# A change to a kernel

A Trainium2 kernel in raw Bass. Each change is traced through the code before it is run; then its result is given, and at the end why.

## The inputs

From the reference program:

~~~python
D_MODEL = 1024
BATCH = 1
SEQ = 256
DEPTH = 2
MLA_HEADS = 8
MLA_NOPE = 64
MLA_ROPE = 32
MLA_V = 64
Q_LORA = 384
KV_LORA = 256
DSA_HEADS = 8
DSA_HEAD_DIM = 64
IDX_HEADS = 8
IDX_DIM = 32
TOPK_MAX = 256
D_FF = 2816
N_EXPERTS = 8
TOP_K = 2
D_FF_EXPERT = 3584
ROPE_THETA = 10000.0
Q_BLOCK = 128
NORM_EPS = 1e-5
MAX_POS_OFFSET = 1024
ALPHA = (2 * DEPTH) ** 0.25
BETA = (8 * DEPTH) ** -0.25
N_DENSE = (DEPTH + 1) // 2
N_MOE = DEPTH // 2
IN_SIZES = (
    Q_LORA,
    KV_LORA,
    MLA_ROPE,
    DSA_HEADS * DSA_HEAD_DIM,
    DSA_HEADS * DSA_HEAD_DIM,
    DSA_HEADS * DSA_HEAD_DIM,
    IDX_HEADS * IDX_DIM,
    IDX_DIM,
    IDX_HEADS,
    2 * D_MODEL,
)
D_IN = sum(IN_SIZES)
kernel_name = "hybrid_mla_dsa_deepnorm_moe"
_drawn_inputs = setup_inputs
def setup_inputs(seed: int = 0) -> dict:
    key = jax.random.key(seed)
    ks = jax.random.split(key, 24)
    def nrm(k, shape, fan_in, s=1.0):
        return jax.random.normal(k, shape, jnp.float32) * (s * fan_in ** -0.5)
    def gain(k, shape):
        return 1.0 + 0.01 * jax.random.normal(k, shape, jnp.float32)
    x = jax.random.normal(ks[0], (BATCH, SEQ, D_MODEL), jnp.float32)
    offset = jax.random.randint(ks[1], (BATCH, 1), 0, MAX_POS_OFFSET, dtype=jnp.int32)
    positions = offset + jnp.arange(SEQ, dtype=jnp.int32)[None, :]
    return {
        "x": x,
        "positions": positions,
        "w_in": nrm(ks[2], (DEPTH, D_MODEL, D_IN), D_MODEL),
        "mla_q_norm": gain(ks[3], (DEPTH, Q_LORA)),
        "w_uq": nrm(ks[4], (DEPTH, Q_LORA, MLA_HEADS * (MLA_NOPE + MLA_ROPE)), Q_LORA),
        "mla_kv_norm": gain(ks[5], (DEPTH, KV_LORA)),
        "w_ukv": nrm(ks[6], (DEPTH, KV_LORA, MLA_HEADS * (MLA_NOPE + MLA_V)), KV_LORA),
        "w_o_mla": nrm(ks[7], (DEPTH, MLA_HEADS * MLA_V, D_MODEL), MLA_HEADS * MLA_V, BETA),
        "w_o_dsa": nrm(ks[8], (DEPTH, DSA_HEADS * DSA_HEAD_DIM, D_MODEL), DSA_HEADS * DSA_HEAD_DIM, BETA),
        "w_out": nrm(ks[9], (DEPTH, D_MODEL, D_MODEL), D_MODEL, BETA),
        "ln1_g": gain(ks[10], (DEPTH, D_MODEL)),
        "ln1_b": 0.01 * jax.random.normal(ks[11], (DEPTH, D_MODEL), jnp.float32),
        "ln2_g": gain(ks[12], (DEPTH, D_MODEL)),
        "ln2_b": 0.01 * jax.random.normal(ks[13], (DEPTH, D_MODEL), jnp.float32),
        "dense_w1": nrm(ks[14], (N_DENSE, D_MODEL, D_FF), D_MODEL),
        "dense_w3": nrm(ks[15], (N_DENSE, D_MODEL, D_FF), D_MODEL),
        "dense_w2": nrm(ks[16], (N_DENSE, D_FF, D_MODEL), D_FF, BETA),
        "moe_router": nrm(ks[17], (N_MOE, D_MODEL, N_EXPERTS), D_MODEL),
        "moe_w1": nrm(ks[18], (N_MOE, N_EXPERTS, D_MODEL, D_FF_EXPERT), D_MODEL),
        "moe_w3": nrm(ks[19], (N_MOE, N_EXPERTS, D_MODEL, D_FF_EXPERT), D_MODEL),
        "moe_w2": nrm(ks[20], (N_MOE, N_EXPERTS, D_FF_EXPERT, D_MODEL), D_FF_EXPERT, BETA),
    }
def setup_inputs(seed=0):
    import zlib
    import numpy as np
    out = dict(_drawn_inputs(seed))
    spreads = {}
    factors = {'mla_q_norm': 8.0, 'mla_kv_norm': 8.0, 'ln1_g': 2.971, 'ln2_g': 2.952, 'ln2_b': 3.467}
    for name, (base, spread) in spreads.items():
        noise = np.random.default_rng([zlib.crc32(name.encode()), seed]).standard_normal(out[name].shape)
        drawn = base * np.exp(spread * noise) if base else spread * noise
        out[name] = __import__('jax').numpy.asarray(drawn.astype(out[name].dtype))
    for name, factor in factors.items():
        out[name] = (out[name] * factor).astype(out[name].dtype)
    return out
~~~

## The kernel

This version passes the check below. Parts that the changes do not touch are left out, as marked.

~~~python
from contextlib import ExitStack
import concourse.bass as bass
from concourse import mybir
ALU = mybir.AluOpType
ACT = mybir.ActivationFunctionType
F32 = mybir.dt.float32
F32R = mybir.dt.float32r
I32 = mybir.dt.int32
AX_X = mybir.AxisListType.X
P = 128
D = 1024
SEQ = 256
T = SEQ // P
DEPTH = 2
KD = D // P
HEADS = 8
# ... lines 17 to 23 left out
EXPERTS = 8
D_FFE = 3584
EPS = 1e-5
ALPHA = (2 * DEPTH) ** 0.25
# ... lines 28 to 40 left out
W = 512
STARTS = sorted(range(0, D_IN, W), key=lambda c: not c <= C_IQ < c + W)
CHUNKS = [(c, min(W, D_IN - c)) for c in STARTS]
NCH = len(CHUNKS)
assert STARTS[0] + W >= C_GA
def chunks_to(col):
    return 1 + sum(c < col for c in STARTS[1:])
DENSE = [(0, D_FF % W)] + [(c, W) for c in range(D_FF % W, D_FF, W)]
NG = D_FFE // W
# ... lines 50 to 63 left out
UNIT = 4 * W
RAW = 7
SPLIT = 3
HEAD, REST = 0, 1
DG = len(DENSE)
PER_DENSE = 6 * DG
def ffn_units(groups):
    units = []
    for g in range(groups):
        units += [("w1", g, 0), ("w1", g, 1), ("w3", g, 0), ("w3", g, 1)]
        if g:
            units += [("w2", g - 1, 0), ("w2", g - 1, 1)]
    return units + [("w2", groups - 1, 0), ("w2", groups - 1, 1)]
def mixer_units(l):
    return ([("in", l, c, k) for c in range(NCH) for k in range(2)] + [("uq", l, 0), ("uq", l, 1), ("ukv", l)]
            + [(w, l, h) for h in range(2) for w in ("oa", "ob")] + [("out", l, h, k) for k in range(2) for h in range(2)])
MIXER = len(mixer_units(0))
LAYER = MIXER + PER_DENSE
STREAM = mixer_units(0) + ffn_units(DG) + mixer_units(1)
JOB = ffn_units(NG)
# ... lines 84 to 89 stand in the diff
    def short(v):
        return float((np.float32(v).view(np.uint32) & np.uint32(0xFFFFC000)).view(np.float32))
    hi = short(TWO_PI)
    mid = short(TWO_PI - hi)
    return hi, mid, TWO_PI - hi - mid
def build(nc, a, out):
    ctx = ExitStack()
    with ctx:
        def sb(name, shape, dt=F32):
            return ctx.enter_context(nc.sbuf_tensor(name, shape, dt))
        def sem(name):
            return ctx.enter_context(nc.semaphore(name))
        where = [(nc.sbuf_base + 63) // 64 * 64]
        def region(size):
            where[0] += size
            return where[0] - size
        def put(name, shape, at, dt=F32):
            return nc.alloc_sbuf_tensor_at(name, shape, dt, offset=at)
        def fixed(name, shape, dt=F32):
            size = 4
# ... lines 110 to 112 left out
        raw = fixed("raw", [P, RAW, UNIT])
        split = fixed("split", [P, SPLIT, 2, UNIT], F32R)
# ... lines 115 to 119 left out
        proj = put("proj", [P, T, D_IN], r_proj)
        r_att = region((2 * 5 * SEQ + 2 * W) * 4)
        cT = put("cT", [P, 2, 5, SEQ], r_att, F32R)
        ropeA = put("ropeA", [P, W], r_att + 2 * 5 * SEQ * 4)
        ropeB = put("ropeB", [P, W], r_att + (2 * 5 * SEQ + W) * 4)
        NSM, NPT = 4, 3
        sm = put("sm", [P, NSM, 384], r_att)
        pT = put("pT", [P, NPT, 384], r_att + NSM * 384 * 4)
        junk = put("junk", [P, Q_LORA], r_att)
        trig = put("trig", [P, T, 2 * NF], r_att + 4096)
        turns = put("turns", [P, T, 2 * NF], r_att + 5120)
        invf = put("invf", [P, NF], r_att + 6144)
        posi = put("posi", [P, T], r_att + 6400, I32)
        posf = put("posf", [P, T], r_att + 6432)
        r_km = region(T * HEADS * QK * 4)
        km = put("km", [P, T, HEADS * QK], r_km)
        r_vm = region(T * HEADS * VDIM * 4)
        vm = put("vm", [P, T, HEADS * VDIM], r_vm)
        r_qT = region(HEADS * SEQ * 4)
        r_kT = region(HEADS * SEQ * 4)
# ... lines 140 to 145 stand in the diff
        dT = put("dT", [P, 2, 4, SEQ], r_dT)
        qTd, kTd = dT[:, 0], dT[:, 1]
        iT = dT[:, 0, 0:3, :]
        causal = fixed("causal", [P, T, SEQ])
        select = fixed("select", [P, T, SEQ])
        score = fixed("score", [P, T, SEQ])
        o_tok = [[proj[:, t, C_DQ + m * W:C_DQ + (m + 1) * W] for t in range(T)] for m in range(2)]
        silu = put("silu", [P, T, W], r_proj)
        hid = put("hid", [P, T, W], r_proj + 4096)
        hT = put("hT", [P, 2, 4, SEQ], r_proj + 8192, F32R)
        xeT = put("xeT", [P, 2, KD, CAP], r_proj + 16384, F32R)
        y = put("y", [P, T, D], r_proj + 24576)
        hT_odd = put("hT_odd", [P, 2, 4, SEQ], r_proj + 16384, F32R)
        oe = put("oe", [P, D], r_dT)
        pick = put("pick", [P, T, CAP], r_km)
        comb_at = put("comb_at", [P, T, CAP], r_km + 1024)
        combT = put("combT", [P, SEQ], r_km + 2048)
        slot_no = put("slot_no", [P, 2 * CAP], r_km + 3072)
        before = put("before", [P, P], r_km + 4096)
        ones = put("ones", [P, P], r_km + 4608)
        wr = put("wr", [P, KD * EXPERTS], r_km + 5120)
        wrs = put("wrs", [P, 2, KD * EXPERTS], r_km + 5376, F32R)
        logitsT = put("logitsT", [EXPERTS, SEQ], r_vm + 1024)
        small = put("small", [P, 192], r_vm)
        rt = small[:, 0:160].rearrange("p (t n) -> p t n", t=T)
        r_list, r_top, r_keys = rt[:, :, 0:16], rt[:, :, 16:24], rt[:, :, 24:32]
        r_sel, r_exp, r_comb, r_pos = (rt[:, :, 32 + 8 * i:40 + 8 * i] for i in range(4))
        r_one = rt[:, :, 72:76]
        cur = small[:, 160:164]
        ident = fixed("ident", [P, P])
        rope32 = fixed("rope32", [P, T, 2, ROPE])
        rope64 = fixed("rope64", [P, T, 2, DH])
        gcol = fixed("gcol", [P, DEPTH, 5])
        expo = fixed("expo", [P, 1])
        stat = fixed("stat", [P, T, 2, 6])
        mv = fixed("mv", [P, T, 2])
        rstd = fixed("rstd", [P, T, 2])
        rms = fixed("rms", [P, T, 4])
        top8 = fixed("top8", [P, T, 8])
        mx = fixed("mx", [P, 16, T])
        den = fixed("den", [P, 16, T])
        rden = fixed("rden", [P, T, HEADS])
        flags = fixed("flags", [1, 64])
        jobs = fixed("jobs", [1, 32], I32)
# ... lines 190 to 195 stand in the diff
        c_rest, o_rest, m_rest, x_rest, h_rest, gat_rest, wr_ready = (
            sem(n) for n in ("latents_rest", "heads_rest", "merged_rest", "x_rest", "hidden_rest", "gathered_rest", "router_split"))
        consts = sem("consts_ready")
        sin_in, trig_done, tables = sem("sin_in_ready"), sem("trig_done"), sem("rope_tables_ready")
        proj_mm, proj_ev = sem("proj_mm"), sem("proj_evacuated")
        idx_roped, dsa_roped, kr_roped, qm_roped = (sem(n) for n in ("idx_roped", "dsa_roped", "kr_roped", "qm_roped"))
        idx_tr, idx_ev, dots_mm, relu_ev, scored, selected = (
            sem(n) for n in ("idx_turned", "idx_evacuated", "dots_mm", "relu_ready", "head_scored", "keys_selected"))
        sq_done, ms_ready, rms_ready, lat_norm, c_tr, c_ev = (
            sem(n) for n in ("squares_summed", "mean_square_ready", "rms_ready", "latents_normed", "latents_turned", "latents_evacuated"))
        uq_mm, uq_ev, ukv_mm, ukv_ev, kr_put = (sem(n) for n in ("uq_mm", "uq_evacuated", "ukv_mm", "ukv_evacuated", "key_rope_placed"))
        dsa_tr, dsa_ev, mq_tr, mq_ev, mk_tr, mk_ev = (
            sem(n) for n in ("dsa_turned", "dsa_evacuated", "mla_q_turned", "mla_q_evacuated", "mla_k_turned", "mla_k_evacuated"))
        qk_mm, row_max, probs, p_tr, p_ev, pv_mm, o_ev = (
            sem(n) for n in ("qk_mm", "row_max_ready", "probs_ready", "probs_turned", "probs_evacuated", "pv_mm", "heads_normed"))
        o_tr, oT_ev, y_mm, merged, m_tr, m_ev, out_mm = (
            sem(n) for n in ("heads_turned", "heads_evacuated", "branches_mm", "merged", "merged_turned", "merged_evacuated", "out_mm"))
        ln_var, ln_rstd, ln_done, x_tr, x_ev = (sem(n) for n in ("ln_variance", "ln_rstd", "ln_done", "x_turned", "x_evacuated"))
        w1_mm, w3_mm, silu_ev, hid_ev, h_tr, h_ev, w2_mm = (
            sem(n) for n in ("w1_mm", "w3_mm", "silu_ready", "hidden_ready", "hidden_turned", "hidden_evacuated", "w2_mm"))
        route_mm, logits_ev, logits_tr, chosen, exp_done, pos_mm, placed, routed = (
            sem(n) for n in ("router_mm", "logits_evacuated", "logits_turned", "experts_chosen", "router_exp_done", "positions_mm", "places_ready", "routed"))
        slot_ids, cur_put, pick_put, comb_put = (sem(n) for n in ("slot_ids_ready", "expert_column_ready", "pick_ready", "combine_ready"))
        gat_mm, gat_ev, comb_tr, comb_ev, oe_ev, sc_mm, y_add = (
            sem(n) for n in ("gather_mm", "gather_evacuated", "combine_turned", "combine_evacuated", "expert_out_ready", "scatter_mm", "y_added"))
        pool_passed = sem("pool_passed_wait")
        dve_step, act_step, pool_step = sem("dve_step"), sem("act_step"), sem("pool_step")
        def number(unit):
            return STREAM.index(unit)
        def used_up(unit):
# ... lines 226 to 240 left out
            return (ya_mm, 2 * l + unit[2] + 1) if kind == "oa" else (y_mm, 4 * l + 2 * (unit[2] + 1))
# ... lines 242 to 249 left out
        def by_k(w, c, n, k0, k):
            return w[k0 * P:(k0 + k) * P, c:c + n].rearrange("(k p) n -> p k n", p=P)
        def source(unit):
            kind = unit[0]
            if kind == "in":
                c, n = CHUNKS[unit[2]]
                return by_k(a["w_in"][unit[1]], c, n, 4 * unit[3], 4), 4, n
            if kind == "out":
                return by_k(a["w_out"][unit[1]], unit[2] * W, W, 4 * unit[3], 4), 4, W
            if kind == "uq":
                return by_k(a["w_uq"][unit[1]], unit[2] * 384, 384, 0, 3), 3, 384
            if kind == "ukv":
                return by_k(a["w_ukv"][unit[1]], 0, 2 * W, 0, 2), 2, 2 * W
            if kind in ("oa", "ob"):
                return by_k(a[{"oa": "w_o_mla", "ob": "w_o_dsa"}[kind]][unit[1]], unit[2] * W, W, 0, 4), 4, W
            c, n = DENSE[unit[1]]
            if kind == "w2":
                return by_k(a["dense_w2"][0], unit[2] * W, W, c // P, n // P), n // P, W
            return by_k(a["dense_" + kind][0], c, n, 4 * unit[2], 4), 4, n
        def shape_of(n):
# ... lines 270 to 275 stand in the diff
            k, cols = shape_of(n)
            act.wait_ge(landed[n % RAW], 16 * (n // RAW + 1))
            if n >= SPLIT:
                act.wait_ge(*used_up(STREAM[n - SPLIT]))
            act.copy(split[:, n % SPLIT, HEAD, 0:k * cols], raw[:, n % RAW, 0:k * cols]).then_inc(heads_made, 1)
        def make_rest(dve, n):
            k, cols = shape_of(n)
            dve.wait_ge(heads_made, n + 1)
            dve.tensor_tensor(split[:, n % SPLIT, REST, 0:k * cols], raw[:, n % RAW, 0:k * cols],
# ... lines 285 to 297 stand in the diff
            eng.wait_ge(routed, 1)
            many = eng.value_load(jobs[0:1, 2 * EXPERTS:2 * EXPERTS + 1], min_val=0, max_val=4)
            with eng.If(many > 0):
                with eng.Fori(0, EXPERTS) as e:
                    crowded = eng.value_load(jobs[0:1, bass.ds(e, 1)], min_val=0, max_val=1)
                    with eng.If(crowded > 0):
                        rank = eng.value_load(jobs[0:1, bass.ds(e + EXPERTS, 1)], min_val=0, max_val=4)
                        body(rank + EXPERTS, e)
            return many
        def all_jobs(eng, job):
            job(0, True)
            with eng.Fori(1, EXPERTS) as e:
                job(e, False)
            return crowded_experts(eng, lambda j, e: job(j, False))
        @block.sync
        def _(sp):
            sp.dma_start(x[:, :, :], a["x"][0].rearrange("(t p) d -> p t d", p=P)).then_inc(x_in, 16)
            for n, unit in enumerate(STREAM):
                if n >= RAW:
                    sp.wait_ge(rests_made, n - RAW + 1)
                src, k, cols = source(unit)
                sp.dma_start(as_weights(raw[:, n % RAW, :], k, cols), src).then_inc(landed[n % RAW], 16)
            def expert_stream(j, e):
                for m, (kind, g, half) in enumerate(JOB):
# ... lines 322 to 330 stand in the diff
                sp.wait_ge(ln_done, T * (2 * DEPTH - 1) + t + 1)
                sp.dma_start(out[0, t * P:(t + 1) * P, :], x[:, t, :]).then_inc(out_done, 16)
            sp.wait_ge(out_done, T * 16)
        def slot_constants(pool):
            pool.wait_ge(merged, 4 * DEPTH)
            pool.memset(r_list[:, :, EXPERTS:16], UNUSED).then_inc(slot_ids, 1)
            pool.memset(ones[:, :], 1.0).then_inc(slot_ids, 1)
            pool.wait_ge(slot_ids, 2)
            pool.affine_select(out=before[:, :], in_=ones[:, :], compare_op=ALU.is_gt, fill=0.0,
                               base=0, pattern=[[1, P]], channel_multiplier=-1).then_inc(slot_ids, 1)
            pool.iota(slot_no[:, :], pattern=[[1, 2 * CAP]], base=0, channel_multiplier=0,
                      allow_small_or_imprecise_dtypes=True).then_inc(slot_ids, 1)
            pool.wait_ge(slot_ids, 4)
        def pool_experts(pool):
            pool.wait_ge(placed, 1)
            def one_hots(j, e, half):
                ids = slot_no[:, half * CAP:(half + 1) * CAP]
                pool.wait_ge(comb_put, j + CREDIT)
                pool.tensor_copy(cur[:, 0:2], r_pos[:, :, bass.ds(e, 1)].rearrange("p t n -> p (t n)"))
                pool.tensor_copy(cur[:, 2:4], r_comb[:, :, bass.ds(e, 1)].rearrange("p t n -> p (t n)")).then_inc(cur_put, 1)
                pool.wait_ge(cur_put, j + 1)
                pool.wait_ge(gat_mm, 2 * j + CREDIT)
                pool.sem_inc(pool_passed, 1)
# ... lines 354 to 361 left out
            pool.sem_inc(comb_put, CREDIT)
            with pool.Fori(0, EXPERTS) as e:
# ... lines 364 to 366 left out
        def _(pool):
# ... lines 368 to 380 left out
            pool.sem_inc(consts, 1)
            for l in range(DEPTH):
# ... lines 383 to 395 left out
        def load_ln(act, l, s):
            g, b = (("ln1_g", "ln1_b"), ("ln2_g", "ln2_b"))[s]
            if s == 0:
                act.wait_ge(y_mm, 4 * (l + 1))
# ... lines 400 to 409 left out
        def act_dense(act):
# ... lines 411 to 418 left out
            def turned(g):
                k = DENSE[g][1] // P
                for t in range(T):
                    act.wait_ge(h_tr, T * g + t + 1)
                    act.copy(hT_of(g)[:, HEAD, 0:k, t * P:(t + 1) * P], blocks(bank[2 * t], k)).then_inc(h_ev, 1)
            for m, (kind, g, half) in enumerate(ffn_units(DG)):
                if (kind, half) == ("w1", 1):
                    silus(g)
                if (kind, half) == ("w2", 0) and g + 1 < DG:
                    turned(g + 1)
                if (kind, g, half) == ("w3", 0, 1):
                    turned(0)
                if m < PER_DENSE - 1:
                    make_head(act, MIXER + m + SPLIT)
        def router_weights(act):
# ... lines 434 to 436 left out
            act.copy(wrs[:, HEAD, :], wr[:, :]).then_inc(wr_ready, 1)
        def act_experts(act):
            act.wait_ge(chosen, 1)
            act.activation(r_exp, r_exp, ACT.Exp).then_inc(exp_done, 1)
            def expert_out(j, h):
                act.wait_ge(w2_mm, 2 * NG * j + (2 * (DG + NG) - 1 + h))
                act.wait_ge(sc_mm, 4 * j + CREDIT)
                act.copy(oe[:, h * W:(h + 1) * W], bank[4 + h][:, :]).then_inc(oe_ev, 1)
            def job(j, is_first):
                def turned(g):
                    act.wait_ge(h_tr, NG * j + (T * DG + g + 1))
                    act.copy(hT[:, HEAD, :, slots_of(g)], blocks(bank[6], 4)).then_inc(h_ev, 1)
# ... lines 449 to 452 left out
                for h in range(2):
                    act.wait_ge(gat_mm, 2 * j + (h + 1 + CREDIT))
                    act.copy(xeT[:, HEAD, 4 * h:4 * h + 4, :], blocks(bank[6 + h], 4)).then_inc(gat_ev, 1)
                if not is_first:
                    job_head(act, j, 2)
                for m, (kind, g, half) in enumerate(JOB):
# ... lines 459 to 463 left out
                    if (kind, g, half) == ("w2", NG - 2, 0):
                        turned(NG - 1)
                    if m + SPLIT < PER_JOB:
                        job_head(act, j, m + SPLIT)
                    if up_end and g:
                        turned(g - 1)
                    if (kind, g, half) == ("w2", 1, 1):
                        act.wait_ge(comb_tr, j + (1 + CREDIT))
                        act.wait_ge(sc_mm, 4 * j + CREDIT)
                        act.copy(combT[:, :], bank[7][:, 0:SEQ]).then_inc(comb_ev, 1)
            act.sem_inc(comb_ev, CREDIT)
            act.sem_inc(oe_ev, CREDIT)
            extra = all_jobs(act, job)
            for h in range(2):
                expert_out(extra + (EXPERTS - 1), h)
        @block.scalar
        def _(act):
            act.dma_start(posi[:, :], a["positions"].rearrange("o (t p) -> p (o t)", p=P), allow_slow_non_contiguous=True).then_inc(small_in, 16)
            act.dma_start(invf[:, :], a["inv_freq"].partition_broadcast(P)).then_inc(small_in, 16)
            for l in range(DEPTH):
                act.dma_start(gcol[:, l, 0:3], a["mla_q_norm"][l].rearrange("(k p) -> p k", p=P), allow_slow_non_contiguous=True).then_inc(small_in, 16)
                act.dma_start(gcol[:, l, 3:5], a["mla_kv_norm"][l].rearrange("(k p) -> p k", p=P), allow_slow_non_contiguous=True).then_inc(small_in, 16)
            def turned_x(k, between):
                for t in range(T):
                    for h in range(2):
                        n = 2 * t + h
                        act.wait_ge(x_tr, 4 * k + n + 1)
                        act.copy(xT[:, HEAD, 4 * h:4 * h + 4, t * P:(t + 1) * P], blocks(bank[n], 4)).then_inc(x_ev, 1)
# ... lines 492 to 494 left out
            for n in range(1, SPLIT):
                make_head(act, n)
            for l in range(DEPTH):
# ... lines 498 to 500 left out
                def chunk(c):
                    c0, n = CHUNKS[c]
                    for t in range(T):
                        k = T * c + t
                        act.wait_ge(proj_mm, T * NCH * l + k + 1)
                        src, dst = bank[k % 4], proj[:, t, c0:c0 + n]
                        raw_cols = max(0, min(n, C_GA - c0))
                        if raw_cols == n:
                            act.copy(dst, src[:, 0:n]).then_inc(proj_ev, 1)
                        elif raw_cols == 0:
                            act.activation(dst, src[:, 0:n], ACT.Sigmoid).then_inc(proj_ev, 1)
                        else:
                            act.copy(dst[:, 0:raw_cols], src[:, 0:raw_cols])
                            act.activation(dst[:, raw_cols:n], src[:, raw_cols:n], ACT.Sigmoid).then_inc(proj_ev, 1)
# ... lines 515 to 524 left out
                def indexer_turned():
                    for t in range(T):
                        act.wait_ge(idx_tr, T * l + t + 1)
                        act.copy(iT[:, :, t * P:(t + 1) * P], blocks(bank[4 + t], 3)).then_inc(idx_ev, 1)
# ... lines 529 to 536 left out
                def latents_turned():
                    for t in range(T):
                        act.wait_ge(c_tr, T * l + t + 1)
                        act.wait_ge(small_in, 6 * 16)
                        for k in range(5):
                            b = bank[4 + 2 * t + k // 4]
                            ins = act.activation(cT[:, HEAD, k, t * P:(t + 1) * P], b[:, (k % 4) * P:(k % 4 + 1) * P], ACT.Copy,
                                                 scale=gcol[:, l, k:k + 1])
                        ins.then_inc(c_ev, 1)
                for m in range(2 * NCH):
                    head(m + SPLIT)
# ... lines 548 to 561 left out
                for h in range(2):
                    head(2 * NCH + h + SPLIT)
                    for t in range(T):
                        act.wait_ge(uq_mm, 4 * l + 2 * h + t + 1)
                        act.copy(qm[:, t, h * 384:(h + 1) * 384], bank[4 + 2 * t + h][:, 0:384]).then_inc(uq_ev, 1)
                head(2 * NCH + 2 + SPLIT)
                for i in range(2):
                    for t in range(T):
                        act.wait_ge(dsa_tr, 4 * l + 2 * i + t + 1)
                        act.copy(dT[:, i, :, t * P:(t + 1) * P], blocks(bank[2 * i + t], 4)).then_inc(dsa_ev, 1)
                for t in range(T):
                    for h in range(2):
                        act.wait_ge(mq_tr, 4 * l + 2 * t + h + 1)
                        act.copy(qTm[:, 4 * h:4 * h + 4, t * P:(t + 1) * P],
# ... lines 576 to 584 left out
                def turned_probs(u):
# ... lines 586 to 589 left out
                    act.copy(pT[:, u % NPT, :], bank[2 + u % 2][:, 0:384]).then_inc(p_ev, 1)
# ... lines 591 to 595 left out
                for m in range(2):
                    for t in range(T):
                        act.wait_ge(o_tr, 4 * l + 2 * m + t + 1)
                        act.copy(oT[:, HEAD, m, :, t * P:(t + 1) * P], blocks(bank[2 * m + t], 4)).then_inc(oT_ev, 1)
                def turned_merged(h):
                    for t in range(T):
                        act.wait_ge(m_tr, 4 * l + 2 * h + t + 1)
                        act.copy(xT[:, HEAD, 4 * h:4 * h + 4, t * P:(t + 1) * P], blocks(bank[4 * (1 - h) + t], 4)).then_inc(m_ev, 1)
                for m in range(21, 28):
                    head(m + SPLIT)
# ... lines 606 to 613 left out
                turned_x(2 * l + 1, first + 28 + SPLIT)
                load_ln(act, l, 1)
                if l == 0:
                    act_dense(act)
                    turned_x(2, LAYER + SPLIT - 1)
                else:
                    act_experts(act)
        def rest_of(dve, dst, src, done):
            return dve.tensor_tensor(dst[REST], src, dst[HEAD].bitcast(F32), ALU.subtract).then_inc(done, 1)
        def dve_dense(dve, step, layer_norm, first_half_stats, add_residual):
# ... lines 624 to 632 left out
            def turned(g):
                k = DENSE[g][1] // P
                for t in range(T):
                    dve.wait_ge(h_ev, T * g + t + 1)
                    rest_of(dve, [hT_of(g)[:, i, 0:k, t * P:(t + 1) * P] for i in (HEAD, REST)], blocks(bank[2 * t], k), h_rest)
            for m, (kind, g, half) in enumerate(ffn_units(DG)):
                if (kind, half) == ("w3", 1):
                    hidden(g)
                if (kind, half) == ("w2", 0) and g + 1 < DG:
                    turned(g + 1)
                if (kind, g, half) == ("w3", 0, 1):
                    turned(0)
# ... lines 645 to 647 left out
                if m < PER_DENSE - 2:
                    make_rest(dve, MIXER + m + SPLIT)
# ... lines 650 to 653 left out
        def dve_experts(dve, step):
            dve.wait_ge(slot_ids, 4)
            lg = bank[7][:, 0:T * EXPERTS].rearrange("p (t e) -> p t e", t=T)
            step(dve.memset(r_keys[:, :, 2:8], UNUSED))
            dve.wait_ge(route_mm, 1)
            dve.tensor_copy(logitsT[:, :], bank[6][0:EXPERTS, 0:SEQ]).then_inc(logits_ev, 1)
            dve.wait_ge(logits_tr, 1)
            step(dve.tensor_copy(r_list[:, :, 0:EXPERTS], lg))
            for t in range(T):
                ins = dve.max(r_top[:, t, :], r_list[:, t, 0:EXPERTS])
# ... lines 664 to 669 left out
            step(dve.tensor_scalar(r_sel, r_list[:, :, 0:EXPERTS], TAKEN * 0.5, None, ALU.is_lt))
            dve.tensor_tensor(r_exp, lg, r_top[:, :, 0:1].to_broadcast([P, T, EXPERTS]), ALU.subtract).then_inc(chosen, 1)
            step(dve.memset(flags[:, :], 0.0))
            dve.wait_ge(pos_mm, 1)
            pos = bank[6][:, 0:T * EXPERTS].rearrange("p (t e) -> p t e", t=T)
            step(dve.scalar_tensor_tensor(out=r_pos, in0=pos, scalar=1.0, in1=r_sel, op0=ALU.add, op1=ALU.mult))
            step(dve.tensor_scalar(r_pos, r_pos, -1.0, None, ALU.add))
            E = EXPERTS
# ... lines 678 to 683 left out
            dve.tensor_tensor(r_comb, r_exp, r_one[:, :, 2:3].to_broadcast([P, T, EXPERTS]), ALU.mult).then_inc(placed, 1)
            make_rest(dve, FIRST + SPLIT - 1)
            for src, dst, by in ((over, s1, 1), (s1, s2, 2), (s2, s4, 4)):
                step(dve.tensor_tensor(dst[:, E:2 * E], src[:, E:2 * E], src[:, E - by:2 * E - by], ALU.add))
# ... lines 688 to 690 left out
            dve.sem_inc(routed, 1)
            def add_up(j):
                for h in range(2):
                    for t in range(T):
                        dve.wait_ge(sc_mm, 4 * j + (2 * h + t + 1 + CREDIT))
                        dve.tensor_tensor(y[:, t, h * W:(h + 1) * W], y[:, t, h * W:(h + 1) * W], bank[SCATTER[h][t]][:, :], ALU.add).then_inc(y_add, 1)
            def job(j, is_first):
# ... lines 698 to 700 left out
                for h in range(2):
                    dve.wait_ge(gat_ev, 2 * j + (h + 1))
                    rest_of(dve, [xeT[:, i, 4 * h:4 * h + 4, :] for i in (HEAD, REST)], blocks(bank[6 + h], 4), gat_rest)
# ... lines 704 to 716 left out
                def turned(g):
                    dve.wait_ge(h_ev, NG * j + (T * DG + g + 1))
                    rest_of(dve, [hT[:, i, :, slots_of(g)] for i in (HEAD, REST)], blocks(bank[6], 4), h_rest)
                for m, (kind, g, half) in enumerate(JOB):
                    if (kind, half) == ("w3", 1):
                        hidden(g)
                    if (kind, g, half) == ("w2", NG - 2, 0):
                        turned(NG - 1)
                    if m + SPLIT < PER_JOB:
                        job_rest(dve, j, m + SPLIT)
                    if (kind, half) == ("w1", 1) and g:
                        turned(g - 1)
            dve.sem_inc(y_add, CREDIT)
            extra = all_jobs(dve, job)
            add_up(extra + (EXPERTS - 1))
            dve.wait_ge(y_add, 4 * extra + (4 * EXPERTS + CREDIT))
        @block.vector
        def _(dve):
# ... lines 735 to 765 left out
            def rope(v, t, heads, d, tab, done=None):
# ... lines 767 to 774 left out
                if done is None:
                    step(ins)
                else:
                    ins.then_inc(done[0], 1)
                    dve.wait_ge(done[0], done[1])
            def rest_x(k, t, h):
                dve.wait_ge(x_ev, 4 * k + 2 * t + h + 1)
                rest_of(dve, [xT[:, i, 4 * h:4 * h + 4, t * P:(t + 1) * P] for i in (HEAD, REST)], blocks(bank[2 * t + h], 4), x_rest)
            def add_residual(t, h, b):
                step(dve.scalar_tensor_tensor(out=x[:, t, h * W:(h + 1) * W], in0=x[:, t, h * W:(h + 1) * W], scalar=ALPHA,
# ... lines 785 to 787 left out
            def half_stats(src, t, h):
                step(dve.bn_stats(stat[:, t, h, :], src[:, t, h * W:(h + 1) * W]))
            def first_half_stats(add, src=x):
                for t in range(T):
                    add(t)
                    half_stats(src, t, 0)
            def layer_norm(k, src, second_half, turned=None):
                def statistics(t):
                    second_half(t)
                    half_stats(src, t, 1)
                    step(dve.bn_aggr(mv[:, t, :], stat[:, t, :, :].rearrange("p a b -> p (a b)")))
                    dve.tensor_scalar(rstd[:, t, 0:1], mv[:, t, 1:2], EPS, None, ALU.add).then_inc(ln_var, 1)
                def centre(t):
                    dve.wait_ge(lnp_in, 32 * (k + 1))
                    step(dve.scalar_tensor_tensor(out=x[:, t, :], in0=src[:, t, :], scalar=mv[:, t, 0:1], in1=lnp[:, 0, :],
                                                  op0=ALU.subtract, op1=ALU.mult))
                def scale(t):
                    dve.wait_ge(ln_rstd, T * k + t + 1)
                    dve.scalar_tensor_tensor(out=x[:, t, :], in0=x[:, t, :], scalar=rstd[:, t, 1:2], in1=lnp[:, 1, :],
                                             op0=ALU.mult, op1=ALU.add).then_inc(ln_done, 1)
                statistics(0)
                centre(0)
# ... lines 810 to 823 stand in the diff
                if t == 0:
                    make_rest(dve, 0)
            for unit in range(1, SPLIT):
                make_rest(dve, unit)
            angles()
            dve.wait_ge(consts, 1)
            for l in range(DEPTH):
                first = LAYER * l
                def rest(m):
                    make_rest(dve, first + m)
                def latents():
                    for t in range(T):
                        dve.wait_ge(sq_done, T * l + t + 1)
                        step(dve.tensor_scalar(rms[:, t, 0:1], rms[:, t, 0:1], 1.0 / Q_LORA, EPS, ALU.mult, ALU.add))
                        dve.tensor_scalar(rms[:, t, 1:2], rms[:, t, 1:2], 1.0 / KV_LORA, EPS, ALU.mult, ALU.add).then_inc(ms_ready, 1)
                def latents_normed():
                    for t in range(T):
                        dve.wait_ge(rms_ready, T * l + t + 1)
                        dve.tensor_scalar(proj[:, t, C_Q:C_KV], proj[:, t, C_Q:C_KV], rms[:, t, 2:3], None, ALU.mult)
                        dve.tensor_scalar(proj[:, t, C_KV:C_KR], proj[:, t, C_KV:C_KR], rms[:, t, 3:4], None, ALU.mult).then_inc(lat_norm, 1)
# ... lines 844 to 883 left out
                def latents_rest():
                    for t in range(T):
                        dve.wait_ge(c_ev, T * l + t + 1)
                        for k in range(5):
                            at = slice(t * P, (t + 1) * P)
                            ins = dve.scalar_tensor_tensor(out=cT[:, REST, k, at], in0=bank[4 + 2 * t + k // 4][:, (k % 4) * P:(k % 4 + 1) * P],
                                                           scalar=gcol[:, l, k:k + 1], in1=cT[:, HEAD, k, at].bitcast(F32),
# ... lines 891 to 893 left out
                for m in range(2 * NCH):
                    rest(m + SPLIT)
# ... lines 896 to 914 left out
                rest(18 + SPLIT)
                for t in range(T):
                    for h in range(2):
                        dve.wait_ge(ukv_mm, 4 * l + 2 * t + h + 1)
                        src = bank[2 * t + h][:, :].rearrange("p (h d) -> p h d", h=4)
                        dve.tensor_copy(heads_of(km[:, t, :], HEADS)[:, 4 * h:4 * h + 4, 0:NOPE], src[:, :, 0:NOPE])
                        dve.tensor_copy(heads_of(vm[:, t, :], HEADS)[:, 4 * h:4 * h + 4, :], src[:, :, NOPE:P]).then_inc(ukv_ev, 1)
# ... lines 922 to 950 left out
                for u in range(16):
                    maxima(u)
                    if u == 4:
                        rest(19 + SPLIT)
                    if u == 8:
                        rest(20 + SPLIT)
# ... lines 957 to 959 left out
                for m in range(2):
                    for t in range(T):
                        dve.wait_ge(oT_ev, 4 * l + 2 * m + t + 1)
                        rest_of(dve, [oT[:, i, m, :, t * P:(t + 1) * P] for i in (HEAD, REST)], blocks(bank[2 * m + t], 4), o_rest)
                def merge(h):
                    for t in range(T):
                        ga, gb = proj[:, t, C_GA + h * W:C_GA + (h + 1) * W], proj[:, t, C_GB + h * W:C_GB + (h + 1) * W]
                        dve.wait_ge(y_mm, 4 * l + 2 * h + t + 1)
# ... lines 968 to 970 left out
                def merged_rest(h):
                    for t in range(T):
                        dve.wait_ge(m_ev, 4 * l + 2 * h + t + 1)
                        rest_of(dve, [xT[:, i, 4 * h:4 * h + 4, t * P:(t + 1) * P] for i in (HEAD, REST)], blocks(bank[4 * (1 - h) + t], 4), m_rest)
# ... lines 975 to 977 left out
                for m in range(21, 28):
# ... lines 979 to 982 left out
                    if (l, m) == (1, 26):
                        dve.wait_ge(wr_ready, 1)
                        dve.tensor_tensor(wrs[:, REST, :], wr[:, :], wrs[:, HEAD, :].bitcast(F32), ALU.subtract).then_inc(wr_ready, 1)
                    if m == 27:
                        first_half_stats(lambda t: out_half(t, 0))
                    rest(m + SPLIT)
# ... lines 989 to 992 left out
                if l == 0:
                    layer_norm(0, x, lambda t: out_half(t, 1), 1)
                    rest(28 + SPLIT)
                    dve_dense(dve, step, layer_norm, first_half_stats, add_residual)
                    make_rest(dve, LAYER + SPLIT - 2)
                    make_rest(dve, LAYER + SPLIT - 1)
# ... lines 999 to 1003 left out
        def product(pe, out_, act_, w, first, last):
            pe.matmul(out_, act_[REST], w[HEAD], start=first, stop=False)
            pe.matmul(out_, act_[HEAD], w[HEAD], start=False, stop=False)
            return pe.matmul(out_, act_[HEAD], w[REST], start=False, stop=last)
        def split_ready(pe, n):
            pe.wait_ge(rests_made, n + 1)
        def x_at(k, t):
            return [xT[:, i, k, t * P:(t + 1) * P] for i in (HEAD, REST)]
        def cols(w, k, c0=0, n=None):
            return [v[:, k, c0:(c0 + n if n else None)] for v in w]
        def pe_mixer(pe, l, tp, turn_x, x_split):
# ... lines 1015 to 1037 left out
                        pe.wait_ge(relu_ev, IDX_HEADS * l + h - 3)
                    for t in range(T):
                        keys = (t + 1) * P
                        ins = pe.matmul(bank[4 + h % 4][:, t * P:t * P + keys], iT[rows, h // 4, t * P:(t + 1) * P],
                                        iT[rows, 2, 0:keys], start=True, stop=True)
                    ins.then_inc(dots_mm, 1)
            def indexer_turn():
                for t in range(T):
                    pe.wait_ge(idx_roped, T * l + t + 1)
                    for i in range(2):
                        tp(bank[4 + t][:, i * P:(i + 1) * P], proj[:, t, C_IQ + i * P:C_IQ + (i + 1) * P])
                    tp(bank[4 + t][:, 2 * P:3 * P], score[:, t, 0:P]).then_inc(idx_tr, 1)
            def latents_turn():
                pe.wait_ge(relu_ev, IDX_HEADS * (l + 1))
                for t in range(T):
                    pe.wait_ge(lat_norm, T * l + t + 1)
                    for k in range(5):
                        ins = tp(bank[4 + 2 * t + k // 4][:, (k % 4) * P:(k % 4 + 1) * P], proj[:, t, k * P:(k + 1) * P])
                    ins.then_inc(c_tr, 1)
# ... lines 1057 to 1066 stand in the diff
                    indexer_turn()
                if m == 5:
                    pe.wait_ge(idx_ev, T * (l + 1))
                    dots(range(0, 4))
                if m == 6:
                    dots(range(4, 8))
                if m == 11:
                    latents_turn()
            pe.wait_ge(c_rest, T * (l + 1))
            def c_at(k, t):
                return [cT[:, i, k, t * P:(t + 1) * P] for i in (HEAD, REST)]
            for h in range(2):
                w = unit("uq", l, h)
                for t in range(T):
                    for i in range(3):
                        ins = product(pe, bank[4 + 2 * t + h][:, 0:384], c_at(i, t), cols(w, i), i == 0, i == 2)
                    ins.then_inc(uq_mm, 1)
            pe.wait_ge(proj_ev, base + T * NCH)
            w = unit("ukv", l)
            for t in range(T):
                for h in range(2):
                    for i in range(2):
                        ins = product(pe, bank[2 * t + h][:, :], c_at(3 + i, t), cols(w, i, h * W, W), i == 0, i == 1)
# ... lines 1090 to 1158 left out
            def branch(name, m, h):
                w = unit(name, l, h)
                for t in range(T):
                    for i in range(4):
                        ins = product(pe, bank[4 * (1 - h) + 2 * m + t][:, :], [oT[:, s_, m, i, t * P:(t + 1) * P] for s_ in (HEAD, REST)],
                                      cols(w, i), i == 0, i == 3)
                    if m:
                        ins.then_inc(y_mm, 1)
                if m == 0:
                    ins.then_inc(ya_mm, 1)
            def turn_merged(h):
                for t in range(T):
                    pe.wait_ge(merged, 4 * l + 2 * h + t + 1)
                    for i in range(4):
                        ins = tp(bank[4 * (1 - h) + t][:, i * P:(i + 1) * P], proj[:, t, C_GA + h * W + i * P:C_GA + h * W + (i + 1) * P])
# ... lines 1174 to 1196 left out
        def pe_dense(pe, tp, turn_x, x_split):
# ... lines 1198 to 1204 left out
            for m, t in [(m, t) for m in range(PER_DENSE) for t in range(T)]:
                if m == 0:
                    turn_x(1, t)
# ... lines 1208 to 1213 left out
                if kind == "w2":
                    pe.wait_ge(h_rest, T * (g + 1))
                    for i in range(n_hid // P):
                        ins = product(pe, bank[4 + 2 * t + half][:, :], [hT_of(g)[:, s_, i, t * P:(t + 1) * P] for s_ in (HEAD, REST)],
# ... lines 1218 to 1234 left out
        def pe_experts(pe, tp, turn_x, x_split):
            w = [wrs[:, i, :].rearrange("p (k e) -> p k e", k=KD) for i in (HEAD, REST)]
            for t in range(T):
                turn_x(3, t)
# ... lines 1239 to 1241 left out
                for i in range(KD):
                    x_i, out_ = x_at(i, t), bank[6][0:EXPERTS, t * P:(t + 1) * P]
                    pe.matmul(out_, w[HEAD][:, i, :], x_i[REST], start=(i == 0), stop=False)
                    pe.matmul(out_, w[REST][:, i, :], x_i[HEAD], start=False, stop=False)
                    ins = pe.matmul(out_, w[HEAD][:, i, :], x_i[HEAD], start=False, stop=(i == KD - 1))
            ins.then_inc(route_mm, 1)
            pe.wait_ge(logits_ev, 1)
            for t in range(T):
                ins = pe.transpose(bank[7][:, t * EXPERTS:(t + 1) * EXPERTS], logitsT[:, t * P:(t + 1) * P], ident[0:EXPERTS, 0:EXPERTS])
# ... lines 1251 to 1253 left out
            E = EXPERTS
# ... lines 1255 to 1259 left out
            def scatter(j):
                pe.wait_ge(comb_ev, j + (1 + CREDIT))
                for h in range(2):
                    pe.wait_ge(oe_ev, 2 * j + (h + 1 + CREDIT))
                    for t in range(T):
                        pe.matmul(bank[SCATTER[h][t]][:, :], combT[:, t * P:(t + 1) * P], oe[:, h * W:(h + 1) * W],
                                  start=True, stop=True).then_inc(sc_mm, 1)
            def job(j, is_first):
# ... lines 1268 to 1286 left out
                for m, (kind, g, half) in enumerate(JOB):
                    n = FIRST + m
                    w = halves(n, 4, W)
# ... lines 1290 to 1297 left out
                    pe.wait_ge(rests_made, PER_JOB * j + (n + 1))
                    if kind == "w2":
                        for i in range(4):
                            ins = product(pe, bank[4 + half][:, :], [hT[:, s_, i, slots_of(g)] for s_ in (HEAD, REST)], cols(w, i),
                                          g == 0 and i == 0, g == NG - 1 and i == 3)
                        ins.then_inc(w2_mm, 1)
                    else:
                        full, first_half, b1 = (w1_mm, w1_half, 0) if kind == "w1" else (w3_mm, w3_half, 1)
                        for i in range(4):
                            ins = product(pe, bank[2 * (g % 2) + b1][:, :], [xeT[:, s_, 4 * half + i, :] for s_ in (HEAD, REST)],
# ... lines 1308 to 1318 left out
            for ready in (gat_mm, comb_tr, sc_mm):
                pe.sem_inc(ready, CREDIT)
            extra = all_jobs(pe, job)
            scatter(extra + (EXPERTS - 1))
        @block.tensor
        def _(pe):
            def tp(dst, src):
                return pe.transpose(dst, src, ident[:, :])
            def turn_x(k, t):
                if k:
                    pe.wait_ge(ln_done, T * (k - 1) + t + 1)
                for h in range(2):
                    for i in range(4):
                        ins = tp(bank[2 * t + h][:, i * P:(i + 1) * P], x[:, t, (4 * h + i) * P:(4 * h + i + 1) * P])
                    ins.then_inc(x_tr, 1)
# ... lines 1334 to 1337 left out
            for l in range(DEPTH):
                pe_mixer(pe, l, tp, turn_x, x_split)
                if l == 0:
                    pe_dense(pe, tp, turn_x, x_split)
                else:
                    pe_experts(pe, tp, turn_x, x_split)
# ... lines 1344 to 1361 left out
~~~

## The check

Each version is built for the chip and then run in the instruction-level simulator with its race detector on. The run must end, and the outputs must be finite and agree with the reference within bounds. A version can fail by a data race, a semaphore race, a deadlock, NaN or inf, wrong values, a read of memory that it has not written, or a refusal by the build. The simulator fills memory that was never written with NaN and refuses most reads of bytes that still belong to an earlier tile.

## Change 1, to the kernel above

~~~diff
--- before.py
+++ after.py
@@ -84,6 +84,7 @@
 FIRST = len(STREAM)
 PER_JOB = len(JOB)
 HALVES = NCH + 2
+EARLY = [FIRST + SPLIT + RAW, FIRST + SPLIT + RAW + 1]
 assert PER_JOB % RAW == 0 and PER_JOB % SPLIT == 0 and len(ffn_units(DG)) == PER_DENSE
 def split_2pi():
     import numpy as np
@@ -140,6 +141,7 @@
         qTm = put("qTm", [QK, HEADS, SEQ], r_qT)
         kTm = put("kTm", [QK, HEADS, SEQ], r_kT)
         oT = put("oT", [P, 2, 2, 4, SEQ], r_qT, F32R)
+        early = [put("early_att", [P, UNIT], r_att), put("early_qT", [P, UNIT], r_qT)]
         relu = put("relu", [P, 4, 384], r_kT)
         lnp = put("lnp", [P, 2, D], r_kT)
         r_dT = region(2 * 4 * SEQ * 4)
@@ -190,6 +192,7 @@
         assert where[0] <= nc.sbuf_usable_end
         bank = [ctx.enter_context(nc.psum_tensor(f"bank{i}", [P, W], F32)) for i in range(8)]
         landed = [sem(f"landed{i}") for i in range(RAW)]
+        landed_early = [sem(f"landed_early{i}") for i in range(len(EARLY))]
         heads_made, rests_made = sem("unit_heads_made"), sem("unit_rests_made")
         x_in, small_in, router_in, lnp_in, out_done = (sem(n) for n in ("x_in", "small_in", "router_in", "lnp_in", "out_done"))
         half_mm, w2_tile, ya_mm, w1_half, w3_half = (sem(n) for n in ("first_halves_mm", "w2_first_tile_mm", "mla_branch_mm", "w1_first_half_mm", "w3_first_half_mm"))
@@ -270,6 +273,10 @@
             return source(STREAM[n])[1:] if n < FIRST else (4, W)
         def as_weights(view, k, n):
             return view[:, 0:k * n].rearrange("p (k n) -> p k n", k=k)
+        def is_early(n, j):
+            return type(j) is int and n in EARLY
+        def landing(n, j):
+            return early[EARLY.index(n)] if is_early(n, j) else raw[:, n % RAW, :]
         def halves(n, k, cols):
             return [as_weights(split[:, n % SPLIT, i, :], k, cols) for i in (HEAD, REST)]
         def make_head(act, n):
@@ -285,13 +292,17 @@
                               split[:, n % SPLIT, HEAD, 0:k * cols].bitcast(F32), ALU.subtract).then_inc(rests_made, 1)
         def job_head(act, j, m):
             n = FIRST + m
-            act.wait_ge(landed[n % RAW], j * (16 * PER_JOB // RAW) + 16 * (n // RAW + 1))
+            if is_early(n, j):
+                act.wait_ge(landed_early[EARLY.index(n)], 16)
+                act.sem_inc(landed[n % RAW], 16)
+            else:
+                act.wait_ge(landed[n % RAW], j * (16 * PER_JOB // RAW) + 16 * (n // RAW + 1))
             act.wait_ge(*job_used_up(j, m - SPLIT))
-            act.copy(split[:, n % SPLIT, HEAD, :], raw[:, n % RAW, :]).then_inc(heads_made, 1)
+            act.copy(split[:, n % SPLIT, HEAD, :], landing(n, j)[:, :]).then_inc(heads_made, 1)
         def job_rest(dve, j, m):
             n = FIRST + m
             dve.wait_ge(heads_made, PER_JOB * j + (n + 1))
-            dve.tensor_tensor(split[:, n % SPLIT, REST, :], raw[:, n % RAW, :],
+            dve.tensor_tensor(split[:, n % SPLIT, REST, :], landing(n, j)[:, :],
                               split[:, n % SPLIT, HEAD, :].bitcast(F32), ALU.subtract).then_inc(rests_made, 1)
         block = ctx.enter_context(nc.Block())
         def crowded_experts(eng, body):
@@ -322,9 +333,15 @@
                     n = FIRST + m
                     w = a["moe_" + kind][0][e]
                     src = by_k(w, half * W, W, 4 * g, 4) if kind == "w2" else by_k(w, g * W, W, 4 * half, 4)
-                    sp.wait_ge(rests_made, PER_JOB * j + (n - RAW + 1))
-                    sp.dma_start(as_weights(raw[:, n % RAW, :], 4, W), src).then_inc(landed[n % RAW], 16)
-            with sp.Fori(0, EXPERTS) as e:
+                    if is_early(n, j):
+                        sp.wait_ge(y_mm, 4 * DEPTH)
+                        done = landed_early[EARLY.index(n)]
+                    else:
+                        sp.wait_ge(rests_made, PER_JOB * j + (n - RAW + 1))
+                        done = landed[n % RAW]
+                    sp.dma_start(as_weights(landing(n, j), 4, W), src).then_inc(done, 16)
+            expert_stream(0, 0)
+            with sp.Fori(1, EXPERTS) as e:
                 expert_stream(e, e)
             crowded_experts(sp, expert_stream)
             for t in range(T):
@@ -810,14 +827,13 @@
                 scale(0)
                 statistics(1)
                 if turned is not None:
-                    rest_x(turned, 0, 0)
+                    for h in range(2):
+                        rest_x(turned, 0, h)
                 centre(1)
-                if turned is not None:
-                    rest_x(turned, 0, 1)
                 scale(1)
                 if turned is not None:
-                    rest_x(turned, 1, 0)
-                    rest_x(turned, 1, 1)
+                    for h in range(2):
+                        rest_x(turned, 1, h)
             for t in range(T):
                 for h in range(2):
                     rest_x(0, t, h)
@@ -1057,10 +1073,8 @@
             for m in range(2 * NCH):
                 for t in range(T):
                     if m == 0:
-                        if l or t == 0:
-                            turn_x(2 * l, t)
-                        if l == 0 and t == 0:
-                            turn_x(0, 1)
+                        for ready in (t,) if l else range(t * T, T):
+                            turn_x(2 * l, ready)
                         x_split(2 * l, t)
                     chunk(m // 2, m % 2, t)
                 if m == 3:
~~~

### Trace

1. The hunks in order.
 - `EARLY` names two stream units.
 - `early` puts two `[P, UNIT]` views at `r_att` and `r_qT`.
 - `landed_early` adds two semaphores.
 - `is_early` and `landing` choose the buffer.
 - `job_head` and `job_rest` read through `landing`; for early units ACT adds 16 to `landed[n % RAW]`.
 - The SP stream peels job 0, loops from 1, and gates early units on `y_mm`.
 - `layer_norm` moves `rest_x(turned, 0, 1)` ahead of `centre(1)`.
 - `pe_mixer` rewrites the choice of `turn_x` calls.

2. Numbers. D_IN is 4552, so NCH = 9 and MIXER = 18+3+4+4 = 29. DENSE has 6 groups, so PER_DENSE = 36 and FIRST = 29+36+29 = 94. NG = 7 gives PER_JOB = 42. EARLY = [104, 105], that is m = 10 and 11, both w1 of g = 2. Their raw slots are 104%7 = 6 and 105%7 = 0. `UNIT` is defined above, and two more semaphores on roughly a hundred stay below the 256 on the core, of which some are reserved.

3. Do the new views fit? UNIT is 2048 fp32, 8192 bytes. `r_att` has 14336 bytes and `r_qT` has 8*256*4 = 8192. Both fit exactly or with room, and `where[0]` does not grow.

4. Who else owns [r_att, r_att+8192)? The printed list is `cT`, `sm`, part of `pT`, `junk`, `trig`, `turns`, `invf`, `posi`, `posf`. `ropeA` begins at +10240, outside. All are mixer or start-up buffers. The expert buffers sit at `r_proj`, `r_km`, `r_vm` and `r_dT`, so none lands on `r_att`. Unprinted lines 115-119 precede the definition of `r_att`, so they cannot place anything there by that name.

5. Who owns `r_qT`? `qTm` and the first half of `oT`, which is 16384 bytes over `r_qT` and `r_kT`. `lnp` and `relu` are in `r_kT`. So the question is whether `oT` is still read when the early load arrives. The gate is `sp.wait_ge(y_mm, 4 * DEPTH)` = 8. `branch` increments `y_mm` once per t when m is 1, over h = 0, 1: four a layer, 8 after the last layer-1 branch. The increment rides on the last matmul of `product`, and the Trainium skill's TensorE page states that matmuls complete in program order, so every `oT` read is finished. ACT and DVE writes of `oT` come before `oT_ev` and `o_rest`, which feed those matmuls.

6. The same gate for `r_att`: PE read `cT` for uq and ukv, and the probabilities, before the branches. DVE wrote `cT` REST before `c_rest`, which PE waited on. The ACT write of `pT` is followed by `p_ev` and the PE read. The exact sm traffic is in left-out lines, but its results feed `o_tr`, ahead of `y_mm`. In addition, SP reaches unit 104 only after unit 103 waited for `rests_made` 97, and rest number 97 is `make_rest(dve, FIRST + SPLIT - 1)`, issued after `placed`. Attention is long past by then.

7. Is the data awaited before reading? ACT at m = 7 calls `job_head(act, 0, 10)`, waits `landed_early[0]` for 16, the full DMA count, then copies `early[0]`. DVE waits `heads_made` 105 and reads the same buffer. Unit 105 is the same with `early[1]`. Neither buffer is loaded again, since `is_early` needs `type(j) is int`. Job 0 passes literal 0 on SP (`expert_stream(0, 0)`) and on ACT and DVE (`job(0, True)`). The loops pass a loop value, and crowded jobs pass `rank + EXPERTS`, neither a plain int. All three engines agree.

8. The count on `landed[6]`. Unit 97 waits 16*14 = 224. The early unit adds 16 by ACT: 240. Unit 111 must see 256. Could the DMA of 111 increment before the ACT addition, so that a wait is met by the wrong one? SP issues 111 after `rests_made` 105, which needs the rest of 104, hence its head, which stands after `act.sem_inc` in ACT's program. So the addition precedes the DMA. The wait for 97 was passed earlier on the same ACT sequence. Slot 0: 98 at 240, 105 adds to 256, 112 waits `rests_made` 106, again after the addition. Job 0 totals 5 DMA increments plus one, 96, matching `j * (16 * PER_JOB // RAW)`: job 1's unit 104 waits 96+240 = 336, still right.

9. Is raw slot 6 safe when 111 overwrites it? Its last reader is the rest of 97, below the 105 waited for. Slot 0 likewise with 98. Unit 106 goes to slot 1, last read by 99, and waits for 100. SP ordering brings no cycle: 104 and 105 now wait for less than before. Job 7's last loads and `crowded_experts(sp, expert_stream)` keep their formulas, and the loop from 1 plus the peeled job covers eight experts, as `all_jobs` does.

10. Operand legality: both early reads are fp32 SBUF on all 128 partitions, 2048 elements, the same shape as the raw slice. `as_weights(landing(n, j), 4, W)` slices 0:2048. All start at partition 0, so no quadrant differs.

11. Layer norm. Does waiting for `x_ev` of (0, 1) before `centre(1)` block? It needs PE `turn_x(k, 0)`, gated by `ln_done` from `scale(0)`, already issued; both halves are in that one call. Then ACT copies n = 0 and 1. ACT may run a `make_head` among them, in lines left out: units 31, 67, 96. Those wait for a landing and for PE use of units 28, 64, 93. Unit 67's landing needs `rests_made` 61, while DVE had already made rests through 65, and 96's needs 90. The uses of 28, 64 and 93 are the matmuls whose results the statistics consume. None waits on `centre(1)`. Pool must produce `ln_rstd` for t = 1, which `scale(1)` waits for; `statistics(1)` precedes the moved call.

12. Hazards around that move: `rest_x` writes `xT` REST and reads bank 1; `centre(1)` reads `x`, `mv` and `lnp`. These are disjoint, `mv` was stepped, and `centre(1)` keeps its step before `scale(1)`. The `x_rest` order stays (0,0), (0,1), (1,0), (1,1).

13. PE: for l = 0, t = 0 gives range(0, 2), turning tiles 0 and 1; t = 1 gives range(2, 2), nothing. For l = 1 it is tile t. Identical to the old calls.

14. Weighing: no fault was followed to an end. The riskiest new access is the DMA into `early_qT` over `oT`, closed by `sp.wait_ge(y_mm, 4 * DEPTH)`. Next is the mixed increment of `landed[6]` and `landed[0]`, ordered by `rests_made`; whether the builder objects to an engine adding to a DMA semaphore is something the Trainium skill does not say. The forecast is that the version should pass.

Verdict before the run: it passes the check (chance of passing: 86 in 100).

### Result

The version passed the check.

## Why change 1 passed

A near version failed with a semaphore race:

~~~text
SemaphoreRace: Activation (I-2023) waits for semaphore $106 landed6 >= 224, which can be met by SP (I-303) (incremented it to 224) and also by SP (I-317) (incremented it to 240): on hardware the wait may pass after either.
~~~

From that version to this one:

~~~diff
--- before.py
+++ after.py
@@ -193,4 +193,5 @@
         bank = [ctx.enter_context(nc.psum_tensor(f"bank{i}", [P, W], F32)) for i in range(8)]
         landed = [sem(f"landed{i}") for i in range(RAW)]
+        landed_early = [sem(f"landed_early{i}") for i in range(len(EARLY))]
         heads_made, rests_made = sem("unit_heads_made"), sem("unit_rests_made")
         x_in, small_in, router_in, lnp_in, out_done = (sem(n) for n in ("x_in", "small_in", "router_in", "lnp_in", "out_done"))
@@ -273,6 +274,8 @@
         def as_weights(view, k, n):
             return view[:, 0:k * n].rearrange("p (k n) -> p k n", k=k)
-        def landing(n, j=0):
-            return early[EARLY.index(n)] if type(j) is int and n in EARLY else raw[:, n % RAW, :]
+        def is_early(n, j):
+            return type(j) is int and n in EARLY
+        def landing(n, j):
+            return early[EARLY.index(n)] if is_early(n, j) else raw[:, n % RAW, :]
         def halves(n, k, cols):
             return [as_weights(split[:, n % SPLIT, i, :], k, cols) for i in (HEAD, REST)]
@@ -290,5 +293,9 @@
         def job_head(act, j, m):
             n = FIRST + m
-            act.wait_ge(landed[n % RAW], j * (16 * PER_JOB // RAW) + 16 * (n // RAW + 1))
+            if is_early(n, j):
+                act.wait_ge(landed_early[EARLY.index(n)], 16)
+                act.sem_inc(landed[n % RAW], 16)
+            else:
+                act.wait_ge(landed[n % RAW], j * (16 * PER_JOB // RAW) + 16 * (n // RAW + 1))
             act.wait_ge(*job_used_up(j, m - SPLIT))
             act.copy(split[:, n % SPLIT, HEAD, :], landing(n, j)[:, :]).then_inc(heads_made, 1)
@@ -327,9 +334,11 @@
                     w = a["moe_" + kind][0][e]
                     src = by_k(w, half * W, W, 4 * g, 4) if kind == "w2" else by_k(w, g * W, W, 4 * half, 4)
-                    if type(j) is int and n in EARLY:
+                    if is_early(n, j):
                         sp.wait_ge(y_mm, 4 * DEPTH)
+                        done = landed_early[EARLY.index(n)]
                     else:
                         sp.wait_ge(rests_made, PER_JOB * j + (n - RAW + 1))
-                    sp.dma_start(as_weights(landing(n, j), 4, W), src).then_inc(landed[n % RAW], 16)
+                        done = landed[n % RAW]
+                    sp.dma_start(as_weights(landing(n, j), 4, W), src).then_inc(done, 16)
             expert_stream(0, 0)
             with sp.Fori(1, EXPERTS) as e:
~~~

The weakest place is `landed[6]`, which serves both unit 97 and early unit 104. An ordinary load of 104 would wait for `rests_made` 98. That puts it after the rest of 97, hence after ACT's wait for 224 on unit 97. The early gate `sp.wait_ge(y_mm, 4 * DEPTH)` gives no such order. SP's wait for unit 103 reaches only `rests_made` 97, which is the rest of unit 96.

The near version still ended both loads in `landed[n % RAW]`. Its message shows the effect: `landed6 >= 224` could be met by I-303, and also by I-317, which took it to 240. These are likely the loads of units 97 and 104. The message shows a wait open to a different increment, one ordered neither after the wait nor after the increment that it counts. The DMA page gives the chip's side: two DMAs in flight on one semaphore can fill each other's count.

Here the early load ends in `landed_early`. ACT itself runs `act.sem_inc(landed[n % RAW], 16)`, after its own wait for 97 in program order. Unit 111 waits for `rests_made` 105, so its load comes after that addition. It finds 240 and makes 256, the value its head awaits. The same holds in slot 0 for units 98, 105 and 112.

The trace in hindsight. The forecast was right. Step 8 decided it: "The wait for 97 was passed earlier on the same ACT sequence", together with the order of the addition before the load of 111. The recount agrees: 224, 240 and 256 in slot 6, 96 per job, and 336 for unit 104 of job 1. Step 14 ranked the load over `oT` as the riskiest access, while the near version broke on the semaphore that step 8 covers. The pass settles the doubt about an engine adding to a DMA semaphore for the build and the simulator only; on the chip this is not run. Step 6 rested partly on left-out lines for `sm`, and step 11 on the left-out lines of `turned_x`, whose copies are printed.

To carry over. When a load in a ring of slots is given an earlier gate, check that its completion increment still comes after the wait for the previous load on the same semaphore, or after that load's own increment; if it comes after neither, a separate buffer is not enough; here the cure was its own semaphore, with the shared count made up by the waiting engine.
